# A change to a kernel

A Trainium2 kernel in Tile. Each change is traced through the code before it is run; then its result is given, and at the end why.

## The inputs

From the reference program:

~~~python
D_MODEL = 1024
BATCH = 1
SEQ = 1024
DEPTH = 2
GRID_W = 64
ROPE_BASE = 10000.0
EPS = 1e-6
Q_BLOCK = 128
N_GROUPS = 4
GROUP_W = D_MODEL // N_GROUPS
MIX_W = N_GROUPS * GROUP_W
A_HEADS = 4
A_NOPE = 64
A_ROPE = 32
A_VDIM = GROUP_W // A_HEADS
A_Q_LORA = 192
A_KV_LORA = 128
A_COLS = A_Q_LORA + A_KV_LORA + A_ROPE
B_HEADS = 4
B_KV_HEADS = 2
B_HDIM = GROUP_W // B_HEADS
B_COLS = (B_HEADS + 2 * B_KV_HEADS) * B_HDIM
C_HEADS = 4
C_HDIM = GROUP_W // C_HEADS
C_NGROUPS = 2
C_STATE = 64
C_CHUNK = 128
C_XBC = GROUP_W + 2 * C_NGROUPS * C_STATE
C_COLS = GROUP_W + C_XBC + 2 * C_HEADS
D_HEADS = 4
D_HDIM = GROUP_W // D_HEADS
D_CHUNK = 64
D_QKV = 3 * GROUP_W
D_COLS = D_QKV + GROUP_W + 4 * D_HEADS
IN_COLS = A_COLS + B_COLS + C_COLS + D_COLS
CONV_W = 3
D_FF = 2816
FFN_CONV_W = 3
kernel_name = "bidir_hybrid_parallel_heads_mla_gqa_ssd_deltanet"
_drawn_inputs = setup_inputs
def setup_inputs(seed: int = 0) -> dict:
    key = jax.random.key(seed)
    ks = iter(jax.random.split(key, 40))
    nrm = lambda shape, scale: jax.random.normal(next(ks), shape, jnp.float32) * scale
    gain = lambda shape: 1.0 + nrm(shape, 0.05)
    log_a = lambda h: jnp.log(jax.random.uniform(next(ks), (DEPTH, 2, h), jnp.float32, 1.0, 16.0))
    def dt_bias(h):
        dt = jnp.exp(jax.random.uniform(next(ks), (DEPTH, 2, h), jnp.float32, math.log(1e-3), math.log(1e-1)))
        return dt + jnp.log(-jnp.expm1(-dt))
    return {
        "x": nrm((BATCH, SEQ, D_MODEL), 1.0),
        "pre_mix_norm": gain((DEPTH, D_MODEL)),
        "w_in": nrm((DEPTH, D_MODEL, IN_COLS), D_MODEL ** -0.5),
        "a_q_norm": gain((DEPTH, A_Q_LORA)),
        "a_w_uq": nrm((DEPTH, A_Q_LORA, A_HEADS * (A_NOPE + A_ROPE)), A_Q_LORA ** -0.5),
        "a_kv_norm": gain((DEPTH, A_KV_LORA)),
        "a_w_ukv": nrm((DEPTH, A_KV_LORA, A_HEADS * (A_NOPE + A_VDIM)), A_KV_LORA ** -0.5),
        "a_out_norm": gain((DEPTH, GROUP_W)),
        "b_q_norm": gain((DEPTH, B_HDIM)),
        "b_k_norm": gain((DEPTH, B_HDIM)),
        "b_out_norm": gain((DEPTH, GROUP_W)),
        "c_conv_w": nrm((DEPTH, CONV_W, C_XBC), CONV_W ** -0.5),
        "c_conv_b": nrm((DEPTH, C_XBC), 0.02),
        "c_a_log": log_a(C_HEADS),
        "c_dt_bias": dt_bias(C_HEADS),
        "c_d_skip": 1.0 + nrm((DEPTH, C_HEADS), 0.1),
        "c_out_norm": gain((DEPTH, GROUP_W)),
        "d_conv_w": nrm((DEPTH, CONV_W, D_QKV), CONV_W ** -0.5),
        "d_a_log": log_a(D_HEADS),
        "d_dt_bias": dt_bias(D_HEADS),
        "d_out_norm": gain((DEPTH, D_HDIM)),
        "w_out": nrm((DEPTH, MIX_W, D_MODEL), MIX_W ** -0.5),
        "post_mix_norm": gain((DEPTH, D_MODEL)),
        "pre_ffn_norm": gain((DEPTH, D_MODEL)),
        "f_w_in": nrm((DEPTH, D_MODEL, 2 * D_FF), D_MODEL ** -0.5),
        "f_conv_w": nrm((DEPTH, FFN_CONV_W, 2 * D_FF), FFN_CONV_W ** -0.5),
        "f_conv_b": nrm((DEPTH, 2 * D_FF), 0.02),
        "f_w_out": nrm((DEPTH, D_FF, D_MODEL), D_FF ** -0.5),
        "post_ffn_norm": gain((DEPTH, D_MODEL)),
    }
def setup_inputs(seed=0):
    import zlib
    import numpy as np
    out = dict(_drawn_inputs(seed))
    spreads = {}
    factors = {}
    for name, (base, spread) in spreads.items():
        noise = np.random.default_rng([zlib.crc32(name.encode()), seed]).standard_normal(out[name].shape)
        drawn = base * np.exp(spread * noise) if base else spread * noise
        out[name] = __import__('jax').numpy.asarray(drawn.astype(out[name].dtype))
    for name, factor in factors.items():
        out[name] = (out[name] * factor).astype(out[name].dtype)
    return out
~~~

## The kernel

This version passes the check below. Parts that the changes do not touch are left out, as marked.

~~~python
import math
from contextlib import ExitStack, contextmanager
import numpy as np
import concourse.bass as bass
import concourse.tile as tile
from concourse import mybir
from concourse.masks import make_identity
F32 = mybir.dt.float32
F32R = mybir.dt.float32r
I32 = mybir.dt.int32
BF16 = mybir.dt.bfloat16
AF = mybir.ActivationFunctionType
ALU = mybir.AluOpType
AX = mybir.AxisListType
PSUM = bass.MemoryType.PSUM
DRAM = bass.MemoryType.DRAM
EPS = 1e-6
IN_A, IN_B, IN_ZC, IN_XBC, IN_DT, IN_QKV, IN_ZD, IN_AB = 0, 352, 864, 1120, 1632, 1640, 2408, 2664
N_MASK = 8 * 128 + 2 * 64 + 2 * 64 + 64
N_ROPE = 8 * (32 + 32 + 64 + 64)
DM = 1024
L = 1024
NT = 8
NK = 8
D_FF = 2816
NFF = D_FF // 128
class Trunk:
    def __init__(self, tc, ctx):
        self.tc = tc
        self.nc = tc.nc
        self.ctx = ctx
        self.uid = 0
    def nm(self, s):
        self.uid += 1
        return f"{s}_{self.uid}"
    def pool(self, stack, name, bufs=1, **kw):
        return stack.enter_context(self.tc.tile_pool(name=name, bufs=bufs, reuse_waits="tile", **kw)
                                   if "space" not in kw else
                                   self.tc.tile_pool(name=name, bufs=bufs, **kw))
    def t(self, pool, shape, dt, tag, **kw):
        return pool.tile(shape, dt, tag=tag, name=self.nm(tag), **kw)
    def setup(self, n4=33, n2=12, n1=24):
        nc = self.nc
        self.n4, self.n2, self.n1 = n4, n2, n1
        self.cst = self.pool(self.ctx, "cst")
        self.mem = self.pool(self.ctx, "mem")
        self.sml = self.pool(self.ctx, "sml", bufs=4)
        self.dr = self.pool(self.ctx, "dr", bufs=2, space=DRAM)
        self.ident = self.t(self.cst, [128, 128], F32, "ident")
        make_identity(nc, self.ident)
    def load_consts(self, masks, rope):
        nc = self.nc
        m = self.t(self.cst, [128, N_MASK], F32, "masks")
        nc.sync.dma_start(m, masks)
        self.mask = [m[:, i * 128:(i + 1) * 128] for i in range(8)]
        o = 8 * 128
        self.lmask = m[:, o:o + 128].rearrange("p (d i) -> p d i", d=2)
        self.half = [m[:, o + 128:o + 192], m[:, o + 192:o + 256]]
        self.ones = m[:, o + 256:o + 320]
        self.rope_src = rope
    def load_rope_a(self):
        a = self.s2([128, 512], nm="ropeA")
        self.nc.gpsimd.dma_start(a, self.rope_src[:, 0:512])
        self.cosA = a[:, 0:256].rearrange("p (t c) -> p t c", t=8)
        self.sinA = a[:, 256:512].rearrange("p (t c) -> p t c", t=8)
    def load_rope_b(self):
        b = self.s4([128, 1024], nm="ropeB")
        self.nc.gpsimd.dma_start(b, self.rope_src[:, 512:1536])
        self.cosB = b[:, 0:512].rearrange("p (t c) -> p t c", t=8)
        self.sinB = b[:, 512:1024].rearrange("p (t c) -> p t c", t=8)
    def s4(self, shape, dt=F32, nm="s4"):
        return self.mem.tile(shape, dt, tag="s4", name=self.nm(nm), bufs=self.n4)
    def s2(self, shape, dt=F32, nm="s2"):
        return self.mem.tile(shape, dt, tag="s2", name=self.nm(nm), bufs=self.n2)
    def s1(self, shape, dt=F32, nm="s1"):
        return self.mem.tile(shape, dt, tag="s1", name=self.nm(nm), bufs=self.n1)
    @contextmanager
    def psum(self, **bufs):
        with self.tc.tile_pool(name=self.nm("ps"), bufs=1, space=PSUM, reuse_waits="tile") as pool:
            old = getattr(self, "ps", None), getattr(self, "psb", None)
            self.ps, self.psb = pool, bufs
            yield
            self.ps, self.psb = old
    def pst(self, tag, shape):
        return self.ps.tile(shape, F32, tag=tag, name=self.nm(tag), bufs=self.psb[tag])
    def p2(self, shape):
        return self.pst("p2", shape)
    def p1(self, shape):
        return self.pst("p1", shape)
    def pt(self, shape):
        return self.pst("pt", shape)
    def sc(self, shape):
        return self.pst("sc", shape)
    def split(self, hi, lo, src, eng=None):
        nc = self.nc
        nc.scalar.activation(out=hi, in_=src, func=AF.Copy)
        (eng or nc.vector).tensor_tensor(lo, src, hi.bitcast(F32), op=ALU.subtract)
    def rstd(self, ss, inv_n, eps, n=1):
        nc = self.nc
        m = 1 if n == 1 else 8 if n <= 8 else 48
        a, y, u = (self.t(self.sml, [128, m], F32, f"rs{m}", bufs=(16 if m == 1 else 8 if m == 8 else 4))[:, :n] for _ in range(3))
        nc.vector.tensor_scalar(a, ss, inv_n, eps, op0=ALU.mult, op1=ALU.add)
        nc.vector.tensor_scalar(y.bitcast(I32), a.bitcast(I32), 1, None, op0=ALU.logical_shift_right)
        nc.vector.tensor_scalar(y.bitcast(I32), y.bitcast(I32), -1, 0x5F3759DF, op0=ALU.mult, op1=ALU.add)
        for _ in range(3):
            if n == 1:
                nc.vector.scalar_tensor_tensor(u, y, a, y, op0=ALU.mult, op1=ALU.mult)
            else:
                nc.vector.tensor_tensor(u, y, y, op=ALU.mult)
                nc.vector.tensor_tensor(u, u, a, op=ALU.mult)
            nc.vector.tensor_scalar(u, u, -0.5, 1.5, op0=ALU.mult, op1=ALU.add)
            nc.vector.tensor_tensor(y, y, u, op=ALU.mult)
        return y
    def bcast_row(self, vec):
        g = self.s4([128, vec.shape[-1]], nm="gain")
        self.nc.sync.dma_start(g, vec.unsqueeze(0).to_broadcast([128, vec.shape[-1]]))
        return g
    def sumsq(self, src):
        ss = self.t(self.sml, [128, 1], F32, "ss")
        junk = self.mem.tile([128, DM], BF16, tag="s2", name=self.nm("junk"), bufs=self.n2)
        self.nc.scalar.activation(out=junk[:, :src.shape[-1]], in_=src, func=AF.Square, accum_out=ss)
        return ss
    def h_mov(self, p, k, h):
        return self.hT[p][h][k // 2][:, k % 2, :]
    def h_sta(self, p, k, i):
        return self.hT[p][i // 4][k // 2][:, k % 2, (i % 4) * 128:(i % 4 + 1) * 128]
    def prenorm(self, xt, gain):
        r = self.rstd(self.sumsq(xt), 1.0 / DM, EPS)
        hn = self.s4([128, DM], nm="hn")
        self.nc.vector.scalar_tensor_tensor(hn, xt, r, gain, op0=ALU.mult, op1=ALU.mult)
        return hn
# ... lines 132 to 146 left out
    def postnorm(self, i, y, x_in, gain, x_out, fresh=False):
        nc = self.nc
        r = self.rstd(self.sumsq(y), 1.0 / DM, EPS)
        xr = self.s4([128, DM], nm="xr")
        nc.sync.dma_start(xr, x_in[i])
        yn = self.s4([128, DM], nm="yn") if fresh else y
        nc.vector.scalar_tensor_tensor(yn, y, r, gain, op0=ALU.mult, op1=ALU.mult)
        nc.gpsimd.tensor_tensor(xr, xr, yn, op=ALU.add)
        nc.sync.dma_start(x_out[i], xr)
        return xr
    def skew(self, n, *stages):
        state = {}
        for step in range(n + len(stages) - 1):
            for k, fn in enumerate(stages):
                i = step - k
                if 0 <= i < n:
                    state[i] = fn(i, state.get(i))
            yield
    def drain(self, gen):
        for _ in gen:
            pass
    def load_T(self, w, c0, eng=None):
        tiles = []
        for kh in range(2):
            raw = self.t(self.mem, [128, 4, 128], F32, "raw", bufs=5)
            self.nc.sync.dma_start(raw, w[kh * 512:(kh + 1) * 512, c0:c0 + 128].rearrange("(k p) c -> p k c", p=128))
            wh = self.mem.tile([128, 4, 128], F32R, tag="s2", name=self.nm("wh"), bufs=self.n2)
            wl = self.mem.tile([128, 4, 128], F32R, tag="s2", name=self.nm("wl"), bufs=self.n2)
            self.split(wh, wl, raw, eng)
            tiles.append((wh, wl))
        return tiles
    def gemm_T(self, tiles, halves_apart=False):
        nc = self.nc
        pm = self.p2([128, L])
        for hs in (((0,), (1,)) if halves_apart else ((0, 1),)):
            for k in range(NK):
                wh, wl = tiles[k // 4]
                for s, p, a, b in ((wh, 0, k == 0, False), (wh, 1, False, False), (wl, 0, False, k == 7)):
                    for h in hs:
                        nc.tensor.matmul(pm[:, h * 512:(h + 1) * 512], s[:, k % 4, :], self.h_mov(p, k, h), start=a, stop=b)
        return pm
# ... lines 188 to 200 left out
    def ffn_first(self, l, P):
        self.ffn_w = self.load_T(P["f_w_in"][l], 0)
    def ffn(self, l, P, tail):
        nc = self.nc
        w_in, w_out = P["f_w_in"][l], P["f_w_out"][l]
        G = 2
        NG = NFF // G
        acc = [None] * NT
        cw = self.t(self.cst, [128, 4, 2 * NFF], F32, "cw", bufs=1)
# ... lines 210 to 214 left out
        def side(pm, fi):
            y = self.s4([128, L], nm="cy")
            self.conv(y, pm, *(cw[:, j, fi:fi + 1] for j in range(4)))
            return y
        def post_gate(f, pm):
            y = side(pm, f)
            for h in range(2):
                hs = slice(h * 512, (h + 1) * 512)
                th = self.s2([128, 512], nm="th")
                nc.scalar.activation(out=th, in_=y[:, hs], func=AF.Tanh)
                nc.vector.scalar_tensor_tensor(y[:, hs], th, 1.0, y[:, hs], op0=ALU.add, op1=ALU.mult)
            gate[f] = y
        def post_up(f, pm):
            y = side(pm, NFF + f)
            g = gate.pop(f)
            nc.vector.tensor_tensor(y, y, g, op=ALU.mult)
            gh, gl = [], []
            for c in range(4):
                a, b = self.s1([128, 256], F32R, "gh"), self.s1([128, 256], F32R, "gl")
                self.split(a, b, y[:, c * 256:(c + 1) * 256])
                gh.append(a)
                gl.append(b)
            gT[f] = gh, gl
        def load_out(f):
            wh = self.s4([128, DM], F32R, "owh")
            wl = self.s4([128, DM], F32R, "owl")
            for c in range(2):
                cs = slice(c * 512, (c + 1) * 512)
                raw = self.t(self.mem, [128, 512], F32, "raw", bufs=5)
                nc.sync.dma_start(raw, w_out[f * 128:(f + 1) * 128, cs])
                self.split(wh[:, cs], wl[:, cs], raw)
            wT[f] = wh, wl
# ... lines 247 to 277 left out
    def conv(self, y, p, w0, w1, w2, b=None):
        nc = self.nc
        n = p.shape[-1]
        if b is None:
            nc.scalar.activation(out=y, in_=p, func=AF.Copy, scale=w1)
        else:
            nc.scalar.activation(out=y, in_=p, func=AF.Identity, scale=w1, bias=b)
        nc.vector.scalar_tensor_tensor(y[:, 1:], p[:, :n - 1], w0, y[:, 1:], op0=ALU.mult, op1=ALU.add)
        nc.vector.scalar_tensor_tensor(y[:, :n - 1], p[:, 1:], w2, y[:, :n - 1], op0=ALU.mult, op1=ALU.add)
def shape_consts():
# ... lines 288 to 290 left out
    same = (t // 64) == (i // 64)
# ... lines 292 to 297 left out
    for rot in (32, 64):
        row = np.repeat(np.arange(16), 64).astype(np.float32)
        col = np.tile(np.arange(64), 16).astype(np.float32)
# ... lines 301 to 305 left out
        sgn = np.tile(np.repeat(np.array([-1.0, 1.0], np.float32), rot // 4), 2)
# ... lines 307 to 309 left out
def bc(ap, axis, n):
    ap = ap.unsqueeze(axis)
    shape = list(ap.shape)
    shape[axis] = n
    return ap.to_broadcast(shape)
class Mix(Trunk):
    def par(self, shape, tag):
        return self.mem.tile(shape, F32, tag="par_" + tag, name=self.nm(tag), bufs=1)
# ... lines 318 to 347 left out
    def silu_inplace(self, y, th):
        nc = self.nc
        nc.scalar.activation(out=th, in_=y, func=AF.Tanh)
        nc.vector.scalar_tensor_tensor(y, th, 1.0, y, op0=ALU.add, op1=ALU.mult)
    def transposed(self, src, sink, n=128):
        for c in range(2):
            pt = self.pt([128, 4, 128])
            for t in range(4):
                self.nc.tensor.transpose(pt[:n, t, :], src(4 * c + t), self.ident)
            sink(c, pt[:n])
# ... lines 358 to 372 left out
    def nat_step(self, wt, i, evac):
        n = wt[0][0].shape[-1]
        po = self.p1([128, 512])[:, :n]
        for k in range(NK):
            for a, b in ((0, 0), (0, 1), (1, 0)):
                self.nc.tensor.matmul(po, self.h_sta(a, k, i), wt[k][b], start=(k == 0 and a == 0 and b == 0), stop=(k == 7 and a == 1))
        evac(i, po)
    def begin(self, l, P):
        w = P["w_in"][l]
        dram = lambda n, s: self.dr.tile(s, F32, name=self.nm(n), tag=n)
        self.pa_d, self.pb_d, self.z_d = dram("pa_d", [L, 352]), dram("pb_d", [L, 512]), dram("z_d", [L, 512])
        self.k_d, self.v_d, self.qT_d = dram("k_d", [L, 256]), dram("v_d", [L, 256]), dram("qT_d", [2, 128, L])
        self.xs_d, self.bn_d, self.bt_d = dram("xs_d", [L, 256]), dram("bn_d", [L, 128]), dram("bt_d", [128, L])
        self.ct_d = dram("ct_d", [8, 128, 2, 128])
        self.params(l, P)
        self.gin = self.par([128, 8, 24], "gin")
        self.wA = self.nat_load(w, [(IN_A, 352), (IN_DT, 8), (IN_AB, 16)])
        self.kT, self.qT = [None, None], [None, None]
    def step_a(self, i):
        nc = self.nc
        def evac(i, po):
            e = self.s2([128, 512], nm="pa")
            nc.scalar.activation(out=e[:, :376], in_=po, func=AF.Copy)
            nc.gpsimd.tensor_copy(self.gin[:, i, :], e[:, 352:376])
            nc.sync.dma_start(self.pa_d[i * 128:(i + 1) * 128, :], e[:, :352])
        self.nat_step(self.wA, i, evac)
# ... lines 399 to 401 left out
        def ev_b(i, po, o):
            e = self.s1([128, 256], nm="pb")
            nc.scalar.activation(out=e, in_=po, func=AF.Copy)
            nc.sync.dma_start(self.pb_d[i * 128:(i + 1) * 128, o:o + 256], e)
        def ev_z(i, po, o):
            th = self.s1([128, 256], nm="zth")
            nc.scalar.activation(out=th, in_=po, func=AF.Tanh, scale=0.5)
            nc.vector.scalar_tensor_tensor(th, th, 1.0, po, op0=ALU.add, op1=ALU.mult)
            nc.sync.dma_start(self.z_d[i * 128:(i + 1) * 128, o:o + 256], th)
# ... lines 411 to 420 left out
    def T_jobs(self, l, P):
        w = P["w_in"][l]
        jobs = []
        for typ, hp in ((1, 0), (0, 0), (1, 1), (0, 1), (2, 0), (2, 1)):
            jobs.append((w, IN_QKV + (typ * 2 + hp) * 128, lambda pm, typ=typ, hp=hp: self.d_tile(typ, hp, pm)))
        for j in (2, 3, 0, 1):
            jobs.append((w, IN_XBC + j * 128, lambda pm, j=j: self.c_tile(j, pm)))
        return jobs
# ... lines 429 to 442 left out
        def norm(c, p):
            sq = th[:, c * 512:(c + 1) * 512]
            p2 = p.rearrange("p t (h c) -> p (t h) c", h=2)
            nc.scalar.activation(out=sq.rearrange("p (a c) -> p a c", c=64), in_=p2, func=AF.Square)
            ss = self.t(self.sml, [128, 8], F32, "ss8")
            nc.vector.tensor_reduce(out=ss, in_=sq.rearrange("p (a c) -> p a c", c=64), axis=AX.X, op=ALU.add)
            r = self.rstd(ss, 1.0, 1e-6, 8)
            if typ == 0:
                nc.vector.tensor_scalar(r, r, 0.125, None, op0=ALU.mult)
            nc.vector.tensor_tensor(nt[:, 4 * c:4 * c + 4, :].rearrange("p t (h c) -> p (t h) c", h=2), p2, bc(r, 2, 64), op=ALU.mult)
# ... lines 453 to 544 left out
    def mixer_c(self, o_d):
# ... lines 546 to 549 left out
        S = lambda c, d: Sin[c // 4][:, c % 4, d]
        v.memset(S(0, 0), 0.0)
        v.memset(S(7, 1), 0.0)
        def load(c):
            xs = self.s1([128, 4, 64], nm="xs")
            nc.sync.dma_start(xs.rearrange("p h c -> p (h c)"), self.xs_d[c * 128:(c + 1) * 128, :])
            return xs
        def xc(xs, c, d):
            X = self.s1([128, 4, 64], nm="X")
            g.tensor_tensor(X, xs, bc(self.dt[:, c, 4 * d:4 * d + 4], 2, 64), op=ALU.mult)
            return X
        def loads(step):
            out = []
            for c in (step, 7 - step):
                bn = self.s1([128, 2, 64], nm="bn")
                nc.sync.dma_start(bn.rearrange("p g c -> p (g c)"), self.bn_d[c * 128:(c + 1) * 128, :])
                out.append((load(c), bn))
            return out
        nxt = loads(0)
        for step in range(7):
# ... lines 570 to 572 left out
            for d, c, to in ((0, step, step + 1), (1, 7 - step, 6 - step)):
                xs, bn = cur[d]
                X = xc(xs, c, d)
# ... lines 576 to 583 left out
        def load_out(c):
            bt, cz, z = self.s1([128, 128], nm="bt"), self.s1([128, 2, 128], nm="cz"), self.s1([128, 4, 64], nm="zc")
            nc.sync.dma_start(bt, self.bt_d[:, c * 128:(c + 1) * 128])
            nc.sync.dma_start(cz, self.ct_d[c])
            nc.sync.dma_start(z.rearrange("p a b -> p (a b)"), self.z_d[c * 128:(c + 1) * 128, 0:256])
            return load(c), bt, cz, z
        nxt = load_out(0)
        for c in range(8):
# ... lines 592 to 602 left out
            for d in range(2):
                Xs.append(xc(xs, c, d))
                R = self.s2([128, 4, 128], nm="R")
# ... lines 606 to 608 left out
                E = self.s2([128, 2, 2, 128], nm="E")
# ... lines 610 to 633 left out
    def d_prep(self):
        nc = self.nc
        v, g = nc.vector, nc.gpsimd
        self.ni_d = self.dr.tile([2, 8, 4, 2, 64, 64], F32, name=self.nm("ni_d"), tag="ni_d")
        self.u_d = self.dr.tile([2, 8, 4, 2, 2, 32, 32], F32, name=self.nm("u_d"), tag="u_d")
        self.x_d = self.dr.tile([2, 8, 4, 2, 32, 32], F32, name=self.nm("x_d"), tag="x_d")
        self.q_d = self.dr.tile([2, 8, 128, 256], F32, name=self.nm("q_d"), tag="q_d")
        self.kdc = self.par([128, 2, 8, 4], "kdc")
        v.tensor_tensor(self.kdc, self.ex[:, 6:8], self.bt.rearrange("p t (d h) -> p d t h", d=2), op=ALU.mult)
        for t in range(8):
            pd = self.p1([128, 2, 4, 64])
            R = self.s2([128, 2, 4, 64], nm="R")
# ... lines 646 to 648 left out
            E = self.s2([128, 2, 4, 64], nm="E")
# ... lines 650 to 671 left out
    def d_inverse(self):
# ... lines 673 to 703 left out
        NX, X = self.s4([128, 8, 4, 32], nm="NX"), self.s4([128, 8, 4, 32], nm="Xi")
# ... lines 705 to 722 left out
    def d_full_inverse(self, t, d):
        nc = self.nc
        U = self.s1([128, 4, 64], nm="U")
# ... lines 726 to 741 left out
    def mixer_d(self, o_d):
# ... lines 743 to 745 left out
        def chunk_ops(t, d):
            U = self.d_full_inverse(t, d)
# ... lines 748 to 778 left out
        S = None
# ... lines 780 to 783 left out
        for s in range(16):
# ... lines 785 to 816 left out
            if s < 15:
                S = S2
# ... lines 819 to 827 left out
        yield
    def scan_out(self, Qt, Od, o_d, s, S, vt, dc, qs):
        nc = self.nc
        v, g = nc.vector, nc.gpsimd
# ... lines 832 to 848 left out
        for d, t, cc in dc:
            rows = slice(64 * cc, 64 * cc + 64)
            dst = Od[t // 4][rows, t % 4]
            src = po[cc][rows, 128:384].rearrange("p (a c) -> p a c", a=4)
            if S is None:
                nc.scalar.activation(out=dst, in_=src, func=AF.Copy)
            elif s < 8:
                v.tensor_tensor(dst, tq[rows], src, op=ALU.add)
            else:
                v.tensor_tensor(tq[rows], tq[rows], src, op=ALU.add)
                g.tensor_tensor(dst, dst, tq[rows], op=ALU.add)
        if s >= 8 and s % 2 == 1:
            for t in (s // 2, (15 - s) // 2):
                self.d_out(t, Od[t // 4][:, t % 4], o_d)
    def d_out(self, t, o, o_d):
        nc = self.nc
        v, g = nc.vector, nc.gpsimd
        sq = self.s1([128, 4, 64])
        nc.scalar.activation(out=sq, in_=o, func=AF.Square)
        ss = self.t(self.sml, [128, 4], F32, "ss4")
        v.tensor_reduce(out=ss, in_=sq, axis=AX.X, op=ALU.add)
        r = self.rstd(ss, 1.0 / 64, EPS, 4)
        z = self.s1([128, 4, 64])
        ck = slice(t * 128, (t + 1) * 128)
        nc.sync.dma_start(z.rearrange("p a b -> p (a b)"), self.z_d[ck, 256:512])
        g.tensor_tensor(z, z, self.og[:, 3, :].rearrange("p (a b) -> p a b", a=4), op=ALU.mult)
# ... lines 875 to 877 left out
    def attend(self, scale, nh, get_q, get_k, get_v, o_nat, passes, done=None):
        nc = self.nc
        v = nc.vector
        state = {}
        def scores(h, t):
            if t == 0:
                state["K"] = get_k(h)
            if t % 4 == 0:
                state["Q"] = get_q(h, t // 4)
            K, Q = state["K"], state["Q"]
            qs = slice((t % 4) * 128, (t % 4) * 128 + 128)
            s = self.p2([128, L])
            for c in range(2):
                for pi, (qi, ki) in enumerate(passes):
                    nc.tensor.matmul(s[:, c * 512:(c + 1) * 512], Q[qi][:, qs], K[ki][:, c * 512:(c + 1) * 512], start=(pi == 0), stop=(pi == len(passes) - 1))
            nm = self.t(self.sml, [128, 1], F32, "nm")
            v.reduce_max(nm, s, axis=AX.X)
            v.tensor_scalar(nm, nm, -scale, None, op0=ALU.mult)
            return h, t, s, nm
        def weights(h, t, s, nm):
            p = self.s4([128, L], nm="p")
            rs = self.t(self.sml, [128, 1], F32, "rs")
            nc.scalar.activation(out=p, in_=s, func=AF.Exp, scale=scale, bias=nm, accum_out=rs)
            v.reciprocal(rs, rs)
            return h, t, p, rs
        def flip(h, t, p, rs):
            pT = self.s4([128, 8, 128], nm="pT")
            self.transposed(lambda k: p[:, k * 128:(k + 1) * 128],
                            lambda c, pt: nc.scalar.activation(out=pT[:, 4 * c:4 * c + 4, :], in_=pt, func=AF.Copy))
            return h, t, pT, rs
        def gather(h, t, pT, rs):
            V = get_v(h)
            pv = self.pt([128, 64])
            for kt in range(8):
                nc.tensor.matmul(pv, pT[:, kt, :], V(kt), start=(kt == 0), stop=(kt == 7))
            nc.scalar.activation(out=o_nat[t // 4][:, t % 4, h * 64:h * 64 + 64], in_=pv, func=AF.Copy, scale=rs)
            if done and h == nh - 1:
                done(t)
        a = b = s = None
        for i in range(nh * 8 + 2):
            if i < nh * 8:
                s = scores(*divmod(i, 8))
            f = flip(*a) if a else None
            a = weights(*s) if s else None
            if b:
                gather(*b)
            b, s = f, None
            yield
    def group_out(self, o_nat, gi, o_d):
        nc = self.nc
        ss = self.t(self.sml, [128, 8], F32, "ss8")
        for t in range(8):
            junk = self.s1([128, 256])
            nc.scalar.activation(out=junk, in_=o_nat[t // 4][:, t % 4, :], func=AF.Square, accum_out=ss[:, t:t + 1])
        r = self.rstd(ss, 1.0 / 256, EPS, 8)
        for t in range(8):
            o = o_nat[t // 4][:, t % 4, :]
            nc.vector.scalar_tensor_tensor(o, o, r[:, t:t + 1], self.og[:, gi, :], op0=ALU.mult, op1=ALU.mult)
            nc.sync.dma_start(o_d[t * 128:(t + 1) * 128, gi * 256:gi * 256 + 256], o)
    def rope(self, eng, out, x, cos, sin, tmp, tmp2):
        r = x.shape[-1] // 4
        eng.tensor_tensor(tmp, x, cos, op=ALU.mult)
        for s in range(2):
            for hf in range(2):
                a, b = (2 * s + hf) * r, (2 * s + 1 - hf) * r
                eng.tensor_tensor(tmp2[..., a:a + r], x[..., b:b + r], sin[..., a:a + r], op=ALU.mult)
        for o in out:
            eng.tensor_tensor(o, tmp, tmp2, op=ALU.add)
    def prep_b(self, l, P):
        nc = self.nc
        v, g = nc.vector, nc.gpsimd
        self.load_rope_b()
        tab = []
        for n in ("b_q_norm", "b_k_norm"):
            gr = self.t(self.mem, [128, 2, 64], F32, "gB", bufs=2)
            nc.gpsimd.dma_start(gr[:, 0, :], P[n][l].unsqueeze(0).to_broadcast([128, 64]))
            for s in range(2):
                for hf in range(2):
                    a, b = (2 * s + hf) * 16, (2 * s + 1 - hf) * 16
                    g.tensor_copy(gr[:, 1, a:a + 16], gr[:, 0, b:b + 16])
            tb = self.s4([128, 2, 8, 64], nm="tabB")
            g.tensor_tensor(tb[:, 0], self.cosB, bc(gr[:, 0, :], 1, 8), op=ALU.mult)
            g.tensor_tensor(tb[:, 1], self.sinB, bc(gr[:, 1, :], 1, 8), op=ALU.mult)
            tab.append(tb)
        V = self.s4([128, 8, 2, 64], nm="Vb")
        kd = []
        qb_d = self.dr.tile([L, 256], F32, name=self.nm("qb_d"), tag="qb_d")
        for p in range(4):
            pb = self.s4([128, 2, 512], nm="pB")
            nc.sync.dma_start(pb, self.pb_d[p * 256:(p + 1) * 256, :].rearrange("(t p) c -> p t c", p=128))
            sq = self.s4([128, 2, 6, 64])
            nc.scalar.activation(out=sq.rearrange("p t h c -> p t (h c)"), in_=pb[:, :, :384], func=AF.Square)
            ss = self.t(self.sml, [128, 12], F32, "ss12", bufs=2)
            v.tensor_reduce(out=ss, in_=sq.rearrange("p t h c -> p (t h) c"), axis=AX.X, op=ALU.add)
            r = self.rstd(ss, 1.0 / 64, EPS, 12)
            for t2 in range(2):
                x3 = pb[:, t2, :384].rearrange("p (h c) -> p h c", h=6)
                v.tensor_tensor(x3, x3, bc(r[:, t2 * 6:t2 * 6 + 6], 2, 64), op=ALU.mult)
            kt = self.s2([128, 2, 2, 2, 64], nm="kdup")
            for tb, h0, hn in ((tab[1], 4, 2), (tab[0], 0, 4)):
                for t2 in range(2):
                    x = pb[:, t2, h0 * 64:(h0 + hn) * 64].rearrange("p (h c) -> p h c", h=hn)
                    t = 2 * p + t2
                    tmp, tmp2 = self.s1([128, hn, 64]), self.s1([128, hn, 64])
                    outs = [kt[:, t2, :, 0, :], kt[:, t2, :, 1, :]] if h0 else [x]
                    self.rope(v, outs, x, bc(tb[:, 0, t, :], 1, hn), bc(tb[:, 1, t, :], 1, hn), tmp, tmp2)
            nc.sync.dma_start(qb_d[p * 256:(p + 1) * 256, :].rearrange("(t p) c -> p t c", p=128), pb[:, :, 0:256])
            kd.append(kt)
            yield
            g.tensor_copy(V[:, 2 * p:2 * p + 2], pb[:, :, 384:512].rearrange("p t (j c) -> p t j c", j=2))
        kh = []
        for j in range(2):
            k = self.s4([128, 8, 128], F32R, "khl")
            def sink(c, pt):
                ks = k[:, 4 * c:4 * c + 4, :]
                nc.scalar.activation(out=ks, in_=pt, func=AF.Copy)
                v.tensor_tensor(ks[64:128], pt[64:128], ks[64:128].bitcast(F32), op=ALU.subtract)
            self.transposed(lambda t: kd[t // 2][:, t % 2, j, :, :].rearrange("p a c -> p (a c)"), sink)
            kh.append(k.rearrange("p t c -> p (t c)"))
            yield
        self.b_state = kh, V, qb_d
    def attend_b(self, tail):
        nc = self.nc
        kh, V, qb_d = self.b_state
        def get_q(h, half):
            qn = self.s2([128, 4, 2, 64], nm="qn")
            for a in range(2):
                nc.sync.dma_start(qn[:, :, a, :], qb_d[half * 512:(half + 1) * 512, h * 64:h * 64 + 64].rearrange("(t p) c -> p t c", p=128))
            pq = self.pt([128, 4, 128])
            for i in range(4):
                nc.tensor.transpose(pq[:, i, :], qn[:, i, :, :].rearrange("p a c -> p (a c)"), self.ident)
            qh, ql = self.s2([128, 512], F32R, "qh"), self.s2([128, 512], F32R, "ql")
            self.split(qh, ql, pq.rearrange("p a c -> p (a c)"))
            return qh, ql
        o_nat = [self.s4([128, 4, 256], nm="oB") for _ in range(2)]
        self.oB = {}
        def done(t):
            o = o_nat[t // 4][:, t % 4, :]
            r = self.rstd(self.sumsq(o), 1.0 / 256, EPS)
            self.oB[t] = self.s1([128, 256], nm="oBn")
            nc.vector.scalar_tensor_tensor(self.oB[t], o, r, self.og[:, 1, :], op0=ALU.mult, op1=ALU.mult)
            if t in (1, 3, 5):
                next(tail)
        yield from self.attend(0.125, 4, get_q, lambda h: (kh[h // 2],), lambda h: (lambda kt: V[:, kt, h // 2, :]), o_nat, ((0, 0), (1, 0)), done)
    def prep_a(self, l, P):
        nc = self.nc
        v, g = nc.vector, nc.gpsimd
        self.load_rope_a()
        wq = []
        for i, (r0, rn) in enumerate(((0, 128), (128, 64))):
            raw = self.t(self.mem, [128, 512], F32, "raw", bufs=5)
            nc.sync.dma_start(raw[:rn, :384], P["a_w_uq"][l, r0:r0 + rn, :])
            ww = self.s4([128, 2, 512], F32R, "wuq")
            nc.scalar.activation(out=ww[:rn, 0, :384], in_=raw[:rn, :384], func=AF.Copy, scale=self.gcol[:rn, i:i + 1])
            v.scalar_tensor_tensor(ww[:rn, 1, :384], raw[:rn, :384], self.gcol[:rn, i:i + 1], ww[:rn, 0, :384].bitcast(F32), op0=ALU.mult, op1=ALU.subtract)
            wq.append(ww[:rn])
        raw = self.t(self.mem, [128, 512], F32, "raw", bufs=5)
        nc.sync.dma_start(raw, P["a_w_ukv"][l])
        wkv = self.s4([128, 2, 512], F32R, "wukv")
        nc.scalar.activation(out=wkv[:, 0, :], in_=raw, func=AF.Copy, scale=self.gcol[:, 2:3])
        v.scalar_tensor_tensor(wkv[:, 1, :], raw, self.gcol[:, 2:3], wkv[:, 0, :].bitcast(F32), op0=ALU.mult, op1=ALU.subtract)
        ssq, ssk = self.t(self.sml, [128, 8], F32, "ss8"), self.t(self.sml, [128, 8], F32, "ss8")
        for t in range(8):
            junk = self.s1([128, 256])
# ... lines 1042 to 1045 left out
            nc.scalar.activation(out=junk[:, :128], in_=src[:, 192:320], func=AF.Square, accum_out=ssk[:, t:t + 1])
        rq = self.rstd(ssq, 1.0 / 192, EPS, 8)
        rk = self.rstd(ssk, 1.0 / 128, EPS, 8)
        VA = []
        qa_d = self.dr.tile([L, 4, 96], F32, name=self.nm("qa_d"), tag="qa_d")
        ka_d = self.dr.tile([L, 4, 96], F32, name=self.nm("ka_d"), tag="ka_d")
        for t in range(8):
            src = self.s2([128, 352], nm="pa2")
            nc.sync.dma_start(src, self.pa_d[t * 128:(t + 1) * 128, :])
            if t % 4 == 0:
                VA.append(self.s4([128, 4, 4, 64], nm="VA"))
            pl = self.pt([128, 3, 128])
            nc.tensor.transpose(pl[:, 0, :], src[:, 0:128], self.ident)
            nc.tensor.transpose(pl[:, 1, :], src[:, 192:320], self.ident)
            nc.tensor.transpose(pl[:64, 2, :], src[:, 128:192], self.ident)
            lh, ll = self.s2([128, 3, 128], F32R, "lh"), self.s2([128, 3, 128], F32R, "ll")
            self.split(lh[:, 0:2, :], ll[:, 0:2, :], pl[:, 0:2, :])
            self.split(lh[:64, 2, :], ll[:64, 2, :], pl[:64, 2, :])
            pq = self.pt([128, 384])
            for i, (a, b) in enumerate(((0, 0), (0, 1), (1, 0))):
                st = (lh, ll)[a]
                nc.tensor.matmul(pq, st[:, 0, :], wq[0][:, b, :384], start=(i == 0), stop=False)
                nc.tensor.matmul(pq, st[:64, 2, :], wq[1][:, b, :384], start=False, stop=(i == 2))
            pk = self.pt([128, 4, 128])
            for i, (a, b) in enumerate(((0, 0), (0, 1), (1, 0))):
                nc.tensor.matmul(pk, (lh, ll)[a][:, 1, :], wkv[:, b, :], start=(i == 0), stop=(i == 2))
            q = self.s2([128, 4, 96], nm="qa")
            nc.scalar.activation(out=q.rearrange("p h c -> p (h c)"), in_=pq, func=AF.Copy, scale=rq[:, t:t + 1])
            k = self.s2([128, 4, 96], nm="ka")
            nc.scalar.activation(out=k[:, :, 0:64], in_=pk[:, :, 0:64], func=AF.Copy, scale=rk[:, t:t + 1])
            nc.scalar.activation(out=VA[-1][:, t % 4], in_=pk[:, :, 64:128], func=AF.Copy, scale=rk[:, t:t + 1])
            tmp, tmp2 = self.s1([128, 4, 32]), self.s1([128, 4, 32])
            cos, sin = self.cosA[:, t, :], self.sinA[:, t, :]
            self.rope(v, [q[:, :, 64:96]], q[:, :, 64:96], bc(cos, 1, 4), bc(sin, 1, 4), tmp, tmp2)
            tmp = self.s1([128, 32])
            tmp2 = self.s1([128, 32])
            self.rope(g, [tmp], src[:, 320:352], cos, sin, tmp, tmp2)
            g.tensor_copy(k[:, :, 64:96], bc(tmp, 1, 4))
            nc.sync.dma_start(qa_d[t * 128:(t + 1) * 128], q)
            nc.sync.dma_start(ka_d[t * 128:(t + 1) * 128], k)
            yield
        self.a_state = VA, qa_d, ka_d
    def attend_a(self, o_d):
        nc = self.nc
        VA, qa_d, ka_d = self.a_state
        def get_q(h, half):
            qn = self.s2([128, 4, 96], nm="qn")
            nc.sync.dma_start(qn, qa_d[half * 512:(half + 1) * 512, h, :].rearrange("(t p) c -> p t c", p=128))
            pq = self.pt([128, 4, 128])
            for i in range(4):
                nc.tensor.transpose(pq[:96, i, :], qn[:, i, :], self.ident)
            qh, ql = self.s2([128, 512], F32R, "qh"), self.s2([128, 512], F32R, "ql")
            self.split(qh[:96], ql[:96], pq[:96].rearrange("p a c -> p (a c)"))
            return qh[:96], ql[:96]
        def get_k(h):
            kn = self.s4([128, 8, 96], nm="kn")
            nc.sync.dma_start(kn, ka_d[:, h, :].rearrange("(t p) c -> p t c", p=128))
            kh, kl = self.s4([128, 8, 128], F32R, "kh"), self.s4([128, 8, 128], F32R, "kl")
            self.transposed(lambda t: kn[:, t, :], lambda c, pt: self.split(kh[:96, 4 * c:4 * c + 4, :], kl[:96, 4 * c:4 * c + 4, :], pt),
                            n=96)
            return kh[:96].rearrange("p t c -> p (t c)"), kl[:96].rearrange("p t c -> p (t c)")
        o_nat = [self.s4([128, 4, 256], nm="oA") for _ in range(2)]
        yield from self.attend(96 ** -0.5, 4, get_q, get_k, lambda h: (lambda kt: VA[kt // 4][:, kt % 4, h, :]), o_nat, ((0, 0), (0, 1), (1, 0)))
        self.group_out(o_nat, 0, o_d)
    def weave(self, *streams):
        items = []
        for i, (gen, n, t0, t1) in enumerate(streams):
            items.append([t0, i, gen, (t1 - t0) / n, True])
        while items:
            it = min(items, key=lambda x: (x[0], x[1]))
            try:
                next(it[2])
                it[0] += it[3]
            except StopIteration:
                items.remove(it)
    def chain(self, *gens):
        for g in gens:
            yield from g
    def mix(self, l, P, o_d, tail):
        first = self.load_T(*self.T_jobs(l, P)[0][:2])
        self.gates()
        self.weave((self.run_T(self.T_jobs(l, P), first, self.nc.gpsimd), 11, 0, 11),
                   (self.nats(l, P), 33, 9.5, 19),
                   (self.d_prep(), 8, 4.5, 9.5),
                   (self.d_inverse(), 66, 9.6, 18),
                   (self.mixer_c(o_d), 15, 11, 19))
        att = self.chain(self.prep_a(l, P), self.attend_a(o_d), self.prep_b(l, P), self.attend_b(tail))
        self.weave((self.mixer_d(o_d), 35, 0, 60), (att, 8 + 34 + 6 + 34, 0, 84))
    def out_proj(self, l, P, o_d, *tail):
        nc = self.nc
        W = []
        for k in range(NK):
            ws = [self.s4([128, DM], F32R, "wo") for _ in range(2)]
            for c in range(2):
                cs = slice(c * 512, (c + 1) * 512)
                raw = self.t(self.mem, [128, 512], F32, "raw", bufs=5)
                nc.sync.dma_start(raw, P["w_out"][l, k * 128:(k + 1) * 128, cs])
                self.split(ws[0][:, cs], ws[1][:, cs], raw)
            W.append(ws)
        def load(i, _):
            op = {1: self.oB.pop(i)}
# ... lines 1147 to 1150 left out
            for c in range(2):
                pt = self.pt([128, 4, 128])
                for k in range(4):
                    nc.tensor.transpose(pt[:, k, :], op[c * 2 + k // 2][:, (k % 2) * 128:(k % 2) * 128 + 128], self.ident)
                for k in range(2):
                    a, b = self.s1([128, 2, 128], F32R, "oh"), self.s1([128, 2, 128], F32R, "ol")
                    self.split(a, b, pt[:, 2 * k:2 * k + 2, :])
                    oh.append(a)
                    ol.append(b)
            return oh, ol
        def product(i, st):
            oh, ol = st
            y = self.p2([128, DM])
            for c in range(2):
                cs = slice(c * 512, (c + 1) * 512)
                for k in range(NK):
                    for s, w in ((oh, 0), (oh, 1), (ol, 0)):
                        nc.tensor.matmul(y[:, cs], s[k // 2][:, k % 2, :], W[k][w][:, cs],
                                         start=(k == 0 and s is oh and w == 0), stop=(k == 7 and s is ol))
            return y
        yield from self.skew(NT, load, product, *tail)
    def run(self, P, out, layers=2):
# ... lines 1173 to 1176 left out
        def first(i, _):
            xt = self.s4([128, DM], nm="x")
            nc.sync.dma_start(xt, x_in[i])
            return self.prenorm(xt, gain)
        with self.psum(p2=2, pt=2, p1=2):
# ... lines 1182 to 1186 left out
    def layer(self, l, P, x_in, out, last):
        tiled = lambda ap: ap.rearrange("(i p) d -> i p d", p=128)
        o_d = self.dr.tile([L, DM], F32, name=self.nm("o_d"), tag="o_d")
        x_mid = tiled(self.dr.tile([L, DM], F32, name=self.nm("x_mid"), tag="x_mid"))
        self.x_out = x_out = tiled(out[0]) if last else tiled(self.dr.tile([L, DM], F32, name=self.nm("x_nxt"), tag="x_nxt"))
        gains, held = [], []
        def flip(i, hn):
            if i < 4:
                self.hT_tile(i, hn)
            else:
                held.append((i, hn))
        def start(i, y):
            if i == 0:
                gains.extend(self.bcast_row(P[n][l]) for n in ("post_mix_norm", "pre_ffn_norm"))
            return self.postnorm(i, y, x_in, gains[0], x_mid, True)
# ... lines 1202 to 1207 left out
        def end():
            gp = self.bcast_row(P["post_ffn_norm"][l])
            st = [lambda i, y: self.postnorm(i, y, x_mid, gp, x_out)]
            if not last:
                gn = self.bcast_row(P["pre_mix_norm"][l + 1])
                self.begin(l + 1, P)
                st += [lambda i, xr: self.prenorm(xr, gn), lambda i, hn: self.hT_tile(i, hn), lambda i, _: self.step_a(i)]
            return st
        self.ffn(l, P, end)
def trunk_kernel(tc, out, masks, rope, **params):
    with ExitStack() as ctx:
        m = Mix(tc, ctx)
        m.setup()
        m.load_consts(masks, rope)
        m.run(params, out)
_NAMES = ["x", "pre_mix_norm", "w_in", "a_q_norm", "a_w_uq", "a_kv_norm", "a_w_ukv", "a_out_norm",
# ... lines 1224 to 1226 left out
def kernel(**inputs):
# ... lines 1228 to 1232 left out
    for name in _NAMES + ["masks", "rope"]:
        a = np.ascontiguousarray({"masks": masks, "rope": rope}[name] if name in ("masks", "rope") else inputs[name])
        arrays[f"in_{name}_dram"] = a
        aps[name] = nc.dram_tensor(f"in_{name}_dram", a.shape, mybir.dt.from_np(a.dtype), kind="ExternalInput").ap()
    out = nc.dram_tensor("out_0_dram", (1, L, DM), F32, kind="ExternalOutput").ap()
# ... lines 1238 to 1242 left out
~~~

## The check

Each version is built for the chip and then run in the instruction-level simulator with its race detector on. The run must end, and the outputs must be finite and agree with the reference within bounds. A version can fail by a data race, a semaphore race, a deadlock, NaN or inf, wrong values, a read of memory that it has not written, or a refusal by the build. The simulator fills memory that was never written with NaN and refuses most reads of bytes that still belong to an earlier tile. Tile gives a tile its slot at its first write; tiles of one tag take their slots in the order in which the code first writes them, while other ready work may be reordered; a deadlock over slots is found when the kernel is built.

## Change 1, to the kernel above

~~~diff
--- before.py
+++ after.py
@@ -48,6 +48,9 @@
         self.dr = self.pool(self.ctx, "dr", bufs=2, space=DRAM)
         self.ident = self.t(self.cst, [128, 128], F32, "ident")
         make_identity(nc, self.ident)
+        self.fold = self.t(self.cst, [128, 64], F32, "fold")
+        for r in (slice(0, 64), slice(64, 128)):
+            nc.gpsimd.tensor_copy(self.fold[r], self.ident[r, r])
     def load_consts(self, masks, rope):
         nc = self.nc
         m = self.t(self.cst, [128, N_MASK], F32, "masks")
@@ -901,26 +904,43 @@
             v.reciprocal(rs, rs)
             return h, t, p, rs
         def flip(h, t, p, rs):
-            pT = self.s4([128, 8, 128], nm="pT")
+            q2 = t % 2
+            if q2 == 0:
+                state["P"] = [[self.s4([128, 4, 256], F32R, "pT") for _ in range(2)] for _ in range(2)]
+                state["rs"] = []
+            pT = state["P"]
+            state["rs"].append(rs)
+            qs = slice(q2 * 128, q2 * 128 + 128)
             self.transposed(lambda k: p[:, k * 128:(k + 1) * 128],
-                            lambda c, pt: nc.scalar.activation(out=pT[:, 4 * c:4 * c + 4, :], in_=pt, func=AF.Copy))
-            return h, t, pT, rs
-        def gather(h, t, pT, rs):
+                            lambda c, pt: self.split(pT[c][0][:, :, qs], pT[c][1][:, :, qs], pt))
+            return (h, t, pT, state["rs"]) if q2 else None
+        def product(h, t, pT, rs):
             V = get_v(h)
-            pv = self.pt([128, 64])
+            pv = self.pt([128, 256])
             for kt in range(8):
-                nc.tensor.matmul(pv, pT[:, kt, :], V(kt), start=(kt == 0), stop=(kt == 7))
-            nc.scalar.activation(out=o_nat[t // 4][:, t % 4, h * 64:h * 64 + 64], in_=pv, func=AF.Copy, scale=rs)
-            if done and h == nh - 1:
-                done(t)
-        a = b = s = None
-        for i in range(nh * 8 + 2):
+                for i in range(2):
+                    nc.tensor.matmul(pv, V(kt), pT[kt // 4][i][:, kt % 4, :], start=(kt == 0 and i == 0), stop=(kt == 7 and i == 1))
+            o = self.s1([128, 256], nm="pv")
+            nc.scalar.activation(out=o, in_=pv, func=AF.Copy)
+            return h, t, o, rs
+        def gather(h, t1, o, rs):
+            pn = self.pt([128, 2, 64])
+            for q2 in range(2):
+                nc.tensor.matmul(pn[:, q2, :], o[:, q2 * 128:q2 * 128 + 128], self.fold, start=True, stop=True)
+            for q2 in range(2):
+                t = t1 - 1 + q2
+                nc.scalar.activation(out=o_nat[t // 4][:, t % 4, h * 64:h * 64 + 64], in_=pn[:, q2, :], func=AF.Copy, scale=rs[q2])
+                if done and h == nh - 1:
+                    done(t)
+        a = b = c = s = None
+        for i in range(nh * 8 + 3):
             if i < nh * 8:
                 s = scores(*divmod(i, 8))
             f = flip(*a) if a else None
             a = weights(*s) if s else None
-            if b:
-                gather(*b)
+            if c:
+                gather(*c)
+            c = product(*b) if b else None
             b, s = f, None
             yield
     def group_out(self, o_nat, gi, o_d):
@@ -959,7 +979,7 @@
             g.tensor_tensor(tb[:, 0], self.cosB, bc(gr[:, 0, :], 1, 8), op=ALU.mult)
             g.tensor_tensor(tb[:, 1], self.sinB, bc(gr[:, 1, :], 1, 8), op=ALU.mult)
             tab.append(tb)
-        V = self.s4([128, 8, 2, 64], nm="Vb")
+        V = [self.s4([128, 8, 128], F32R, "Vb") for _ in range(2)]
         kd = []
         qb_d = self.dr.tile([L, 256], F32, name=self.nm("qb_d"), tag="qb_d")
         for p in range(4):
@@ -984,7 +1004,8 @@
             nc.sync.dma_start(qb_d[p * 256:(p + 1) * 256, :].rearrange("(t p) c -> p t c", p=128), pb[:, :, 0:256])
             kd.append(kt)
             yield
-            g.tensor_copy(V[:, 2 * p:2 * p + 2], pb[:, :, 384:512].rearrange("p t (j c) -> p t j c", j=2))
+            for j in range(2):
+                self.split(V[j][:, 2 * p:2 * p + 2, 0:64], V[j][:, 2 * p:2 * p + 2, 64:128], pb[:, :, 384 + 64 * j:448 + 64 * j], g)
         kh = []
         for j in range(2):
             k = self.s4([128, 8, 128], F32R, "khl")
@@ -1018,7 +1039,7 @@
             nc.vector.scalar_tensor_tensor(self.oB[t], o, r, self.og[:, 1, :], op0=ALU.mult, op1=ALU.mult)
             if t in (1, 3, 5):
                 next(tail)
-        yield from self.attend(0.125, 4, get_q, lambda h: (kh[h // 2],), lambda h: (lambda kt: V[:, kt, h // 2, :]), o_nat, ((0, 0), (1, 0)), done)
+        yield from self.attend(0.125, 4, get_q, lambda h: (kh[h // 2],), lambda h: (lambda kt: V[h // 2][:, kt, :]), o_nat, ((0, 0), (1, 0)), done)
     def prep_a(self, l, P):
         nc = self.nc
         v, g = nc.vector, nc.gpsimd
@@ -1052,8 +1073,8 @@
         for t in range(8):
             src = self.s2([128, 352], nm="pa2")
             nc.sync.dma_start(src, self.pa_d[t * 128:(t + 1) * 128, :])
-            if t % 4 == 0:
-                VA.append(self.s4([128, 4, 4, 64], nm="VA"))
+            if t % 2 == 0:
+                VA.append(self.s4([128, 2, 4, 128], F32R, "VA"))
             pl = self.pt([128, 3, 128])
             nc.tensor.transpose(pl[:, 0, :], src[:, 0:128], self.ident)
             nc.tensor.transpose(pl[:, 1, :], src[:, 192:320], self.ident)
@@ -1073,7 +1094,9 @@
             nc.scalar.activation(out=q.rearrange("p h c -> p (h c)"), in_=pq, func=AF.Copy, scale=rq[:, t:t + 1])
             k = self.s2([128, 4, 96], nm="ka")
             nc.scalar.activation(out=k[:, :, 0:64], in_=pk[:, :, 0:64], func=AF.Copy, scale=rk[:, t:t + 1])
-            nc.scalar.activation(out=VA[-1][:, t % 4], in_=pk[:, :, 64:128], func=AF.Copy, scale=rk[:, t:t + 1])
+            V = VA[-1][:, t % 2]
+            nc.scalar.activation(out=V[:, :, 0:64], in_=pk[:, :, 64:128], func=AF.Copy, scale=rk[:, t:t + 1])
+            v.scalar_tensor_tensor(V[:, :, 64:128], pk[:, :, 64:128], rk[:, t:t + 1], V[:, :, 0:64].bitcast(F32), op0=ALU.mult, op1=ALU.subtract)
             tmp, tmp2 = self.s1([128, 4, 32]), self.s1([128, 4, 32])
             cos, sin = self.cosA[:, t, :], self.sinA[:, t, :]
             self.rope(v, [q[:, :, 64:96]], q[:, :, 64:96], bc(cos, 1, 4), bc(sin, 1, 4), tmp, tmp2)
@@ -1105,7 +1128,7 @@
                             n=96)
             return kh[:96].rearrange("p t c -> p (t c)"), kl[:96].rearrange("p t c -> p (t c)")
         o_nat = [self.s4([128, 4, 256], nm="oA") for _ in range(2)]
-        yield from self.attend(96 ** -0.5, 4, get_q, get_k, lambda h: (lambda kt: VA[kt // 4][:, kt % 4, h, :]), o_nat, ((0, 0), (0, 1), (1, 0)))
+        yield from self.attend(96 ** -0.5, 4, get_q, get_k, lambda h: (lambda kt: VA[kt // 2][:, kt % 2, h, :]), o_nat, ((0, 0), (0, 1), (1, 0)))
         self.group_out(o_nat, 0, o_d)
     def weave(self, *streams):
         items = []
~~~

### Trace

1. Hunks in order.
 - `setup`: new `cst` tile `fold` [128,64] F32 (256 B per partition), filled by two GpSimd copies from `ident`.
 - `attend`: `flip` fills four s4 tiles [128,4,256] F32R per pair of query tiles. `product` uses a `pt` bank [128,256] and an s1 tile `pv`. `gather` uses a `pt` bank [128,2,64] and `fold`. The loop has 35 trips and a third stage variable `c`.
 - `prep_b`: V becomes two s4 tiles [128,8,128] F32R, filled by `split` on ScalarE and GpSimd.
 - `attend_b`: the V lambda changes to `V[h // 2][:, kt, :]`.
 - `prep_a`: four VA tiles [128,2,4,128] F32R, hi from ScalarE, lo from VectorE.
 - `attend_a`: the VA lambda changes to `VA[kt // 2][:, kt % 2, h, :]`.

2. `fold`. For r = 0:64 and r = 64:128, `self.fold[r]` is [64,64] and `self.ident[r, r]` is the diagonal block, so fold[p, c] = 1 when p % 64 = c. Input and output start on the same partition, both lie in SBUF, and all 128 rows are written in `setup`, after `make_identity`. The Tile dependency orders the copies behind the identity. Closed.

3. The arithmetic. `matmul(pv, V(kt), pT[kt // 4][i][:, kt % 4, :])` has stationary [128 keys, 128] and moving [128 keys, 256 queries], giving [128,256] fp32 = 1 KiB in one bank. Rows 0:64 hold Vhi^T P and rows 64:128 hold Vlo^T P, with P = hi + lo summed over i. The group has 16 matmuls: start only at kt=0, i=0, stop at kt=7, i=1. Then `o[:, 128 cols]` as stationary times `fold` gives [128 queries, 64] = the top half plus the bottom half, transposed. That is P·V for each query, then scaled by `rs[q2]`. Both operands are F32R in the first product and both F32 in the second.

4. Could the second `start=True` into `pn[:, 1, :]` spoil `pn[:, 0, :]`? Both share a bank and all quadrants. The Trainium skill's PSUM page says that a first matmul clears only bits, not data. Each column group here is one matmul with start and stop, so nothing is accumulated afterwards. The ScalarE reads follow both matmuls in code, and Tile serializes accesses of two engines to the same bank within one tile.

5. Loop by hand. At i=0, scores(0) and weights(0) run. At i=1, flip(0) has q2=0: four new tiles, `state["rs"] = []`, returns None. At i=2, flip(1) returns (0,1,pT,[rs0,rs1]). At i=3, flip(2) makes a new list and new tiles (the returned tuple keeps the old objects), then product of pair (0,1). At i=4, gather of (0,1). Last: i=31 scores(31); i=32 flip(31); i=33 product; i=34 gather. The range has 35 trips, so the last pair is gathered. In a middle trip, i=9, product runs with h=0, t=7 taken from the tuple, so `get_v(0)` is right although `state["K"]` already belongs to head 1. Each column half of pT is written by its own flip: qs 0:128 for even t, 128:256 for odd, c=0,1 for kt 0..7. Every byte read by `product` has been written.

6. The tag `rs` in `sml` has 4 slots. Does the longer life exceed them? For pair (0,1), rs0 is written at i=0 and last read in gather at i=4, which stands after weights(4) in the code. Weights(4) wants a fifth slot: rs0, rs1, rs2, rs3 occupy the four. So the Exp that writes rs4 waits for the first `activation(... scale=rs[0])` of gather(0,1).
   Does that gather in turn need the Exp? It needs `pn`, a `pt` slot, whose predecessors in tag order are get_q's `pq` of scores(4) and the two of flip(3). Flip(3) reads p(3), whose Exp took the slot of rs3 freely. It also needs `o` from product at i=3. It takes no s4 slot behind p(4) and reads nothing written by Exp(4). So gather is ready while the Exp waits, and other ready work may be reordered past it; the wait is one-way.
   At i=5, rs5 needs rs1, which the second activation of the same gather frees. In general rs(t+4) waits on a gather at trip t+4 or earlier with the same shape. In `attend_b`, `done(t)` with `next(tail)` comes only after the odd tile's activation, and the even tile's `done` feeds nothing to the release. No cycle follows.

7. The s4 tag has 33 slots of 4 KiB. All new shapes are exactly 4 KiB: 4·256·4, 8·128·4 and 2·4·128·4 bytes. At trip t+1 (t even) four new pT tiles are first written while the previous pair's four are still waiting for `product` later in the same trip. `product` cannot overtake, as its `pt` tile stands behind flip's in tag order. So up to eight pT tiles can coexist.
   `attend_a`: VA 4, o_nat 2, kn/kh/kl 3, p 2, pT 8, og 1 = 20, leaving 13 for `mixer_d`. Printed parts of it show Od (two, by `Od[t // 4]`) and a Qt. The rest lies in left-out lines of mixer_d, chunk_ops and d_full_inverse, so this sum stays open but shows no overflow.

8. `attend_b` with `tail`. The name and `self.oB.pop(i)` suggest that tail is `out_proj`; the defining lines in `layer` are left out. Its first step would take 16 `wo` tiles. done(1) of head 3 falls at trip 28. At trip 29, pT of (2,3) and (4,5) make 8, W 16, V 2, kh 2, o_nat 2, og 1, p 1 or 2: at most 33, even counting V[0] and kh[0], whose last accesses are in head 1. Trip 31 repeats that count. At trip 32, pair (4,5) is gone: W 16, pT 4, o_nat 2, V 2, kh 2, og 1, gains 2, xr, yn: 31. This fits 33.

9. s1 has 24 slots. `pv` adds one tile, written in `product` and freed by the next trip's gather matmuls, which precede `done` and its loads in the code. oB tiles are taken in the same t order as before. Two tiles of one pair are now done together, but next(tail) still follows t = 1, 3, 5, so `oB.pop(0..2)` finds its keys. Closed.

10. `split` into pT. ScalarE writes `pT[c][0][:, :, qs]` [128,4,128] from PSUM; VectorE computes `src - hi` with one PSUM input and one SBUF input. At most one tensor input from PSUM is allowed, and that holds. In `prep_b`, GpSimd does the subtraction with `pb` (SBUF) and V (SBUF), so the no-PSUM rule holds. The slices: `384 + 64 * j : 448 + 64 * j` gives j=0 384:448, j=1 448:512, shape [128,2,64], equal to `V[j][:, 2p:2p+2, 0:64]`. Rope writes only `pb` columns 0:256 or kt, and the norm touches 0:384, so the V columns are raw.

11. `prep_a`. t=0..7 yields four VA tiles, and `VA[-1][:, t % 2]` is [128,4,128]. hi fills 0:64, lo fills 64:128 by `pk*rk - hi`, one PSUM input, pointer scalar `rk[:, t:t+1]` in SBUF. The reads `VA[kt // 2][:, kt % 2, h, :]` cover kt 0..7 fully. The name `V` is local and not otherwise used in the printed lines there.

12. Pacing. `weave` still gets 8+34+6+34, while each attend now yields 35 times. The number only sets the stride; streams end by StopIteration. Only the interleaving with mixer_d shifts slightly.

13. Weighing. No certain fault was met in arithmetic, coverage, operands or PSUM use. The riskiest new accesses are the fifth `rs` tile and the eight live pT tiles. The first is closed by gather's `scale=rs[q2]` activation depending on nothing behind the waiting Exp; the second by 33 of 33 slots in attend_b, with the mixer_d overlap unseen. The forecast is a pass, with a slot deadlock as the remaining risk.

Verdict before the run: it passes the check (chance of passing: 77 in 100).

### Result

The version deadlocked.

~~~text
DeadlockException: Deadlock detected!
Tile cw_5708_27810 (needed by I-27811, InstDMACopy from kernel.py::214) is waiting for a slot of tag 'cw' of pool 'cst' (bufs=1); all of that tag's slots are held by cw_2417_11362.
Tile gB_4862_24199 (needed by I-24200, InstDMACopy from kernel.py::973) is waiting for a slot of tag 'gB' of pool 'mem' (bufs=2); all of that tag's slots are held by gB_1571_7751, gB_1573_7760.
Tile raw_2067_9840 (needed by I-9841, InstDMACopy from kernel.py::1165) is waiting for a slot of tag 'raw' of pool 'mem' (bufs=5); all of that tag's slots are held by raw_2058_9816, raw_2059_9820, raw_2062_9826, raw_2063_9830, raw_2066_9836.
Tile p2_1064_5467 (needed by I-5468, InstMatmult from kernel.py::895) is waiting for a slot of tag 'p2' of pool 'ps_5' (bufs=2); all of that tag's slots are held by p2_1038_5353, p2_1045_5386.
Tile rs_1043_5378 (needed by I-5379, InstActivation from kernel.py::903) is waiting for a slot of tag 'rs' of pool 'sml' (bufs=4); all of that tag's slots are held by rs_1015_5244, rs_969_5059, rs_992_5154, rs_998_5182.
Tile p1_1084_5552 (needed by I-5554, InstMatmult from kernel.py::842) is waiting for a slot of tag 'p1' of pool 'ps_5' (bufs=2); all of that tag's slots are held by p1_1061_5452, p1_1062_5458.
If the tiles on a line above must be live at the same time, raise bufs= for their tag or give some of them another tag.
  line 1261, in kernel: with tile.TileContext(nc) as tc:
~~~

## Trying a fix

`rs_1043_5378` is the fifth row-sum tile of `attend`. Its Exp waits while `rs_969`, `rs_992`, `rs_998` and `rs_1015`, the sums of tiles 0 to 3, fill the four slots. The first is released by the `scale=rs[q2]` activation in `gather`, which change 1 moved to trip 4, after `weights` of tile 4. That activation is also the first write of `o_nat[0]`, an `s4` tile; the same waiting Exp first writes `p`, an earlier `s4` tile. First writes of one tag keep code order, so release and Exp wait for each other. `p2_1064` waits behind the unread scores `p2_1038` and `p2_1045`. A repair must supply a fifth sum slot. Advancing `gather` would disturb the pipeline; a separate tag with enough slots leaves left-out users of `rs`, if any, alone.

~~~diff
--- before.py
+++ after.py
@@ -900,5 +900,5 @@
         def weights(h, t, s, nm):
             p = self.s4([128, L], nm="p")
-            rs = self.t(self.sml, [128, 1], F32, "rs")
+            rs = self.t(self.sml, [128, 1], F32, "rsum", bufs=6)
             nc.scalar.activation(out=p, in_=s, func=AF.Exp, scale=scale, bias=nm, accum_out=rs)
             v.reciprocal(rs, rs)
~~~

With six slots the Exp of tile 4 takes a fifth slot, `p` is written, and `o_nat[0]` can follow. The Exp of tile 5 needs at most a sixth, and later sums find slots freed by gathers of earlier trips. The same holds when `o_nat[1]` is first written at trip 8. The space added is a few small columns. The remaining risk is a shortage of `s4` slots, with eight `pT` tiles beside the partly unseen `mixer_d`, which the early deadlock may have hidden. Chance of passing: 77 in 100.

The patched version passed the check.

The run confirms that more sum slots end the deadlock and that the `s4` slots suffice; it was not repeated on a chip. It does not show that six are needed: five sums overlap. Nor must a repair add a slot: by the same rule, calling `gather` before `weights` within a trip would put the release of the first sum ahead of the Exp of tile 4; that was not run. The patch cures the fault for the check and gives up only a little SBUF. The cause's "unread scores" is inaccurate: `reduce_max` reads each score tile before its Exp, which still needs it.

## Why change 1 failed

By the stated rule of Tile, a tile takes its slot at its first write, and the first writes of one tag keep code order. `o_nat` and `p` share the tag `s4`, so the first `gather` activation cannot pass an Exp that stands before it in the code. In the passing kernel that `gather` follows `weights(2)`: only three sums are asked for by then, and four slots hold them.

On a chip. The build stops while the instructions are being ordered, so no program exists and nothing reaches a chip.

The trace in hindsight. Step 6 found the fifth `rs` tile and the wait on `gather`, then closed it with "It takes no s4 slot behind p(4)". That was false: it left out `o_nat`, which is named before `attend` runs but first written in `gather`. Listing the `s4` first writes in code order would have shown it.

Step 7 counted both `o_nat` tiles, which serves for a peak count but does not show the order of first writes. Step 13 rested on step 6. The trips of step 5 and the trip 28 of step 8 recount correctly, and the patched version's pass agrees with the open sum of `s4` slots in step 7.

To carry over. When a change delays the release of a tile, check whether the releasing instruction, or one that it depends on, also makes the first write of a tile in another tag; in Tile that write must follow every earlier first write of its tag, including one by the instruction that waits for the slot to be released.
